# A change to a kernel

A Trainium2 kernel in raw Bass. Each change is traced through the code before it is run; then its result is given, and at the end why.

## The inputs

From the reference program:

~~~python
D_MODEL = 2048
BATCH = 1
SEQ = 128
DEPTH = 4
DEC_BATCH = 1
DEC_SEQ = 256
PAST_LEN = 128
GRID_W = 64
N_MIXERS = 3
N_A = (DEPTH + 2) // 3
N_B = (DEPTH + 1) // 3
N_C = DEPTH // 3
NORM_EPS = 1e-6
MLA_HEADS = 16
QK_NOPE = 128
QK_ROPE = 64
V_HEAD = 128
KV_LORA = 512
MLA_WIDTH = MLA_HEADS * V_HEAD
MLA_NQ = MLA_HEADS * (QK_NOPE + QK_ROPE)
MLA_IN = MLA_NQ + KV_LORA + QK_ROPE + MLA_WIDTH
ROPE_BASE = 10000.0
Q_BLOCK = 128
S5_WIDTH = D_MODEL
S5_GROUP = 16
S5_GROUPS = S5_WIDTH // S5_GROUP
S5_STATE = 64
DT_MIN = 1e-3
DT_MAX = 1e-1
GLA_HEADS = 4
GLA_DK = D_MODEL // 2 // GLA_HEADS
GLA_DV = D_MODEL // GLA_HEADS
GATE_RANK = 16
GATE_NORM = 16.0
GLA_CHUNK = 64
GLA_NK = GLA_HEADS * GLA_DK
GLA_NV = GLA_HEADS * GLA_DV
GLA_IN = 2 * GLA_NK + 2 * GLA_NV + 2 * GATE_RANK
kernel_name = "hybrid_diffusion_mla_s5_gla_step"
~~~

The reference program's inputs, by name, type and shape:

~~~text
x_prompt: float32 [1, 128, 2048]
x_sample: float32 [1, 256, 2048]
cache_mla_ckv: float32 [1, 2, 128, 512]
cache_mla_krope: float32 [1, 2, 128, 64]
state_s5: float32 [1, 1, 2, 128, 64, 2]
state_gla: float32 [1, 1, 2, 4, 256, 512]
c: float32 [1, 2048]
c_ctx: float32 [2048]
ada_w: float32 [4, 2048, 6144]
ada_b: float32 [4, 6144]
norm_pre: float32 [4, 2048]
norm_post: float32 [4, 2048]
mla_w_in: float32 [2, 2048, 5696]
mla_kv_norm: float32 [2, 512]
mla_w_ukv: float32 [2, 512, 4096]
mla_w_out: float32 [2, 2048, 2048]
s5_w_in: float32 [1, 2048, 4096]
s5_a_re: float32 [1, 2, 128, 64]
s5_a_im: float32 [1, 2, 128, 64]
s5_log_dt: float32 [1, 2, 128]
s5_b_re: float32 [1, 2, 128, 64, 16]
s5_b_im: float32 [1, 2, 128, 64, 16]
s5_c_re: float32 [1, 2, 128, 16, 64]
s5_c_im: float32 [1, 2, 128, 16, 64]
s5_d: float32 [1, 2048]
s5_w_glu: float32 [1, 2048, 2048]
s5_b_glu: float32 [1, 2048]
s5_w_out: float32 [1, 2048, 2048]
gla_w_in: float32 [1, 2048, 6176]
gla_w_g2: float32 [1, 2, 16, 1024]
gla_b_g: float32 [1, 2, 1024]
gla_norm: float32 [1, 512]
gla_w_out: float32 [1, 2048, 2048]
~~~

## The kernel

This version passes the check below. Parts that the changes do not touch are left out, as marked.

~~~python
from contextlib import ExitStack
import numpy as np
import concourse.bass as bass
from concourse import mybir
ALU = mybir.AluOpType
ACT = mybir.ActivationFunctionType
AX = mybir.AxisListType
F32 = mybir.dt.float32
U32 = mybir.dt.uint32
F32R = mybir.dt.float32r
P = 128
D = 2048
# ... lines 13 to 20 left out
GC = 512
# ... lines 22 to 26 left out
SG, SC, SN, ST = 128, 16, 64, 8
SCH = TOK // ST
SCX = CTX // ST
GH, GDK, GDV, GRANK, GCH = 4, 256, 512, 16, 64
# ... lines 31 to 38 left out
HB, SLICE = 16, 752
# ... lines 40 to 62 left out
def layer_jobs(layers):
    jobs = []
    for l in layers:
        jobs += {
            0: [(f"q{l}", 8, 384), (f"ckv{l}", 1, GC), (f"krope{l}", 1, ROPE), (f"gate{l}", 4, GC), (f"ukv{l}", 2, GC),
                (f"out{l}", 4, GC)],
            1: [(f"{name}{l}", 4, GC) for name in ("u", "gate", "glu", "out")],
            2: [(f"glr{l}", 1, 2 * GRANK)] + [(f"{name}{l}", n, GC) for name, n in GLA_ORDER] + [(f"out{l}", 4, GC)],
        }[l % 3]
    return jobs
def banks_used(name):
    if name[:3] in ("ckv", "out") or name[0] == "v" or (name[0] == "q" and name[1:].isdigit()):
# ... lines 75 to 80 left out
def ada_after(layers):
    at, n = {}, ADA_START
    for l in layers:
        if l + 1 < DEPTH:
            hosts = {0: [("q", 8), ("ckv", 1), ("gate", 4), ("out", 3)], 1: [("u", 4), ("gate", 4), ("glu", 4)],
# ... lines 86 to 109 left out
def build(nc, ins, outs, consts, layers=range(DEPTH)):
    ctx = ExitStack()
    with ctx:
# ... lines 113 to 116 left out
        raw = sb("raw", [P, 4, 4, GC])
        with nc.sbuf_tensor("w_hi", [P, 2, 4, GC], F32R) as w_hi, nc.sbuf_tensor("w_lo", [P, 2, 4, GC], F32R) as w_lo:
            pass
        mrow = sb("mrow", [P, 8 * 2 * GC])
# ... lines 121 to 133 left out
        ADA_AFTER = ada_after(layers)
# ... lines 135 to 156 left out
        ada_used = sem("ada_used")
# ... lines 158 to 176 left out
        class Stages:
            def __init__(self, eng):
                self.eng, self.n = eng, 0
            def at(self, name):
                assert stage_names[self.n] == name, (stage_names[self.n], name)
                self.eng.drain().then_inc(stage_done, 1)
                self.n += 1
                self.eng.wait_ge(stage_done, 3 * self.n)
# ... lines 185 to 188 left out
        def chunk_landed(eng, name, g, s):
            r = RING[name, g, s]
            eng.wait_ge(landed[r % 4], 16 * (r // 4 + 1))
        def chunk_summed(eng, n):
            name, g, s = dense[n]
            if s == 3 and banks_used(name):
                eng.wait_ge(sums_ready, SUMS[name, g] + banks_used(name))
            else:
                eng.wait_ge(chunk_used, sum(k[2] < 3 or not banks_used(k[0]) for k in dense[:n + 1]))
        def raw_of(name, g, s):
            return raw[:, RING[name, g, s] % 4, :, :]
        def load_chunk(sp, name, g, s, src, cols):
            r = RING[name, g, s]
            if r >= 4:
                before, n, q = ring[r - 4]
                if before == "ada":
                    sp.wait_ge(ada_used, 4 * n + q + 1)
                else:
                    sp.wait_ge(lo_ready, chunk(before, n, q) + 1)
            nc.sync.dma_start(raw_of(name, g, s)[:, :, 0:cols], src).then_inc(landed[r % 4], 16)
        def load_ada(sp, a, s):
            wv = w["ada_w"][a // ADA_LAYER].rearrange("(s k p) n -> s p k n", k=4, p=P)
            col = (a % ADA_LAYER) * GC
            load_chunk(sp, "ada", a, s, wv[s, :, :, col:col + GC], GC)
        def load_part(sp, name, g, s, src, cols):
            load_chunk(sp, name, g, s, src, cols)
            if (name, g) in ADA_AFTER:
                load_ada(sp, ADA_AFTER[name, g], s)
        def load_job(sp, name, groups, weight, col0, cols=GC):
            load_parts(sp, name, weight, col0, cols, 0, 4 * groups)
        def load_parts(sp, name, weight, col0, cols, first, end):
            wv = weight.rearrange("(s k p) n -> s p k n", k=4, p=P)
# ... lines 221 to 227 stand in the diff
                for m in range(banks_used(name)):
                    if s == 0 and taken_before(name, g, m):
                        pe.wait_ge(bank_taken[m], taken_before(name, g, m))
                    if s == 0 and bank_wait:
                        bank_wait(m)
                    for k in range(4):
                        kt = 4 * s + k
                        first, last = kt == 0, kt == KT - 1
                        if tiles is not None:
                            width = tiles[m]
                            at = sum(tiles[:m])
                            for n, (wp, hp) in enumerate(((w_hi, hT_hi), (w_hi, hT_lo), (w_lo, hT_hi))):
                                mm = nc.tensor.matmul(banks[m][0:width, 0:TOK], wp[:, slot, k, at:at + width],
                                                      hp[:, kt, :], start=(first and n == 0), stop=(last and n == 2))
                        else:
                            for n, (hp, wp) in enumerate(((hT_hi, w_hi), (hT_hi, w_lo), (hT_lo, w_hi))):
                                mm = nc.tensor.matmul(banks[m][:, 0:cols], hp[:, kt, m * P:(m + 1) * P],
                                                      wp[:, slot, k, 0:cols],
                                                      start=(first and n == 0), stop=(last and n == 2))
                    if s == 3:
# ... lines 248 to 253 stand in the diff
                    between(s)
        def pe_ada_part(pe, a, s):
            if s == 0 and a and a - 1 not in ADA_TURNED_APART:
                pe_ada_turn(pe, a - 1)
            chunk_landed(pe, "ada", a, s)
            for k in range(4):
                at = 2 * (4 * s + k)
                mm = nc.tensor.matmul(banks[4][32 * k:32 * k + 32, :], silu_pad[:, at:at + 32], raw_of("ada", a, s)[:, k, :],
                                      start=(s == 0), stop=(s == 3), skip_group_check=True)
            mm.then_inc(ada_used, 1)
        def pe_ada(pe, a):
            for s in range(4):
                pe_ada_part(pe, a, s)
        def pe_ada_turn(pe, a):
            pe.wait_ge(ada_copied, a + 1)
            if a - 1 in ADA_READ:
                pe.wait_ge(ada_turned, a + ada_reads(a))
            for j in range(4):
                at = 8 * (a % ADA_LAYER) + 2 * j
                nc.tensor.matmul(banks[5][:, at:at + 2], ada_rows(a)[:, j * P:(j + 1) * P], ada_pick, start=True, stop=True)
            nc.tensor.drain().then_inc(ada_turned, 1)
        def ada_reads(a):
            return sum(r < a for r in ADA_READ)
        def ada_rows(a):
            at = [place for end, place in ((8, 6144), (21, 22240), (24, 12800), (32, 12288), (36, 19200), (48, 12928)) if a < end]
            return view(at[0], GC)
        def act_ada(a):
            nc.scalar.wait_ge(ada_used, 4 * (a + 1))
            if a == ADA_START:
                nc.scalar.wait_ge(x_saved, 16)
            act_copy(ada_rows(a), banks[4][:, :])
            nc.scalar.drain().then_inc(ada_copied, 1)
# ... lines 286 to 293 left out
        def split_chunk(eng, name, g, s):
            cols = [j[2] for j in jobs if j[0] == name][0]
            n = chunk(name, g, s)
            raw_ = raw_of(name, g, s)
            if cols == 384:
                parts = [(slice(0, 256), 0, NOPE), (slice(256, 384), NOPE, NOPE + ROPE)]
                src = raw_[:, :, 0:cols].rearrange("p k (h n) -> p k h n", h=2)
                pick = lambda to, out, a, b: (to[:, n % 2, :, out].rearrange("p k (h n) -> p k h n", h=2), src[:, :, :, a:b])
            elif cols == ROPE:
                parts = [(slice(d * ROPE, (d + 1) * ROPE), 0, ROPE) for d in range(2)]
                pick = lambda to, out, a, b: (to[:, n % 2, :, out], raw_[:, :, a:b])
            else:
                parts = [(slice(0, cols), 0, cols)]
                pick = lambda to, out, a, b: (to[:, n % 2, :, out], raw_[:, :, a:b])
            if eng == "act":
                chunk_landed(nc.scalar, name, g, s)
                if n >= 2:
                    chunk_summed(nc.scalar, n - 2)
                for part in parts:
                    dst, src_ = pick(w_hi, *part)
                    nc.scalar.activation(dst, src_, ACT.Copy)
                nc.scalar.drain().then_inc(hi_ready, 1)
            else:
                nc.vector.wait_ge(hi_ready, n + 1)
                for part in parts:
                    dst, src_ = pick(w_lo, *part)
                    nc.vector.tensor_tensor(dst, src_, pick(w_hi, *part)[0], ALU.subtract)
                nc.vector.drain().then_inc(lo_ready, 1)
        def split_next(eng, name, g):
# ... lines 323 to 345 stand in the diff
                act_ada(ADA_AFTER[name, groups - 1])
        def bank_ready(eng, name, g, m):
            eng.wait_ge(sums_ready, SUMS[name, g] + m + 1)
        def bank_free(eng, m):
            eng.drain().then_inc(bank_taken[m], 1)
        h_splits = {"act": 0, "dve": 0}
        def split_h(eng, quarters=range(4), h32=h32):
            for q in quarters:
                k = slice(4 * q, 4 * q + 4)
                h_splits[eng] += 1
                if eng == "act":
                    nc.scalar.activation(hT_hi[:, k, :], h32[:, k, :], ACT.Copy)
                    nc.scalar.drain().then_inc(h_hi_ready, 1)
                else:
                    nc.vector.wait_ge(h_hi_ready, h_splits[eng])
                    nc.vector.tensor_tensor(hT_lo[:, k, :], h32[:, k, :], hT_hi[:, k, :], ALU.subtract)
        def act_copy(out, in_):
            return nc.scalar.activation(out, in_, ACT.Copy)
        VEC = {"c_ctx": (0, 0), "c": (0, 16), "b_glu": (0, 32), "d": (0, 48), "norm_pre": (0, 64),
               "norm_post": (1, 0), "gla_b_g": (1, 64), "ada0": (2, 0), "ada1": (3, 0)}
        rows_v = view(6656, 4, P)
        def vec(name, at=0, n=16):
            tile_, col = VEC[name]
# ... lines 369 to 432 left out
                for k in range(8 * half, 8 * half + 8):
                    for t in range(NT):
                        nc.tensor.transpose(banks[k % 8][:, t * P:(t + 1) * P], xn[:, t, k * P:(k + 1) * P],
                                            ident[:, :])
                st.at(f"norm{l}.turned{half}")
                st.at(f"norm{l}.copied{half}")
            st.at(f"norm{l}.split")
        def pe_spread_gate(pe, l):
            pe.wait_ge(gates_ready, parked(l))
            for c in range(2):
                for k in range(KT):
                    nc.tensor.matmul(banks[c * 4 + k // 4][:, (k % 4) * P:(k % 4 + 1) * P],
                                     G_small[:, k, c:c + 1].broadcast_to([P, P]), ident[:, :],
                                     start=True, stop=True)
        def pe_out(pe, st, l):
            st.at(f"out{l}.gate_copied")
            def last_turned(s):
                if l == 0 and s == 0:
                    pe_ada_turn(pe, 23)
            for g in range(4):
                group_sums(pe, f"out{l}", g, None, between=last_turned if g == 3 else None)
            st.at(f"out{l}.projected")
            st.at(f"out{l}.stats")
# ... lines 456 to 470 stand in the diff
            if l == 0:
                pe_ada_turn(pe, 20)
            st.at(f"mix{l}.projected")
            st.at(f"mix{l}.kv_rstd")
            st.at(f"mix{l}.kv_normed")
            for kt in range(4):
                for t in range(4):
                    nc.tensor.transpose(banks[kt][:, t * P:(t + 1) * P], ckv_sb[:, t, kt * P:(kt + 1) * P], ident[:, :])
            nc.tensor.transpose(banks[4][:, TOK:KEYS], kr_sb[:, 3, :], ident[:, :])
            nc.tensor.transpose(banks[4][:, 0:ROPE], krT[0:ROPE, 0:CTX], ident[0:ROPE, 0:ROPE])
            st.at(f"mix{l}.kv_transposed")
            st.at(f"mix{l}.kv_copied")
            for j in range(9):
                src = qr[:, j, CTX:TOK] if j < 8 else krT[:, CTX:TOK]
                nc.tensor.matmul(banks[j // 2][:, (j % 2) * LAT:(j % 2 + 1) * LAT], swap_t, src, start=True, stop=True)
            st.at(f"mix{l}.rotated")
            st.at(f"mix{l}.roped")
            pe_attention(pe, st, l)
        def seen(t):
            return (0, CTX) if t == 0 else (CTX, KEYS)
        kv_ready = sem("kv_ready")
        kv_copied = sem("kv_copied")
        scores_ready = sem("scores_ready")
# ... lines 494 to 498 left out
        def split_pair(eng, l, pair):
            if pair < 8:
                split_chunk(eng, f"ukv{l}", pair // 4, pair % 4)
            else:
                split_next(eng, f"ukv{l}", 1)
        def score_bank(h, t):
            return banks[2 * (h % 2) + (t == 2)][:, 384:512] if t == 0 else banks[2 * (h % 2) + (t == 2)][:, 0:384]
        def copy_piece(eng, l, pair, j):
            unit, copy = {"act": (nc.scalar, act_copy), "dve": (nc.vector, nc.vector.tensor_copy)}[eng]
            if j % 2 != (eng == "dve"):
# ... lines 509 to 585 left out
        def act_program(act):
# ... lines 587 to 593 left out
            for a in range(ADA_START):
                act_ada(a)
# ... lines 596 to 601 left out
            split_next("act", None, 0)
# ... lines 603 to 622 left out
        def act_out(act, st, l):
# ... lines 624 to 626 left out
            def write(g):
                for t in range(NT):
                    bank_ready(nc.scalar, f"out{l}", g, t)
                    act_copy(o_sb[:, t, g * GC:(g + 1) * GC], banks[t][:, :])
                    nc.scalar.activation(sq_junk[:, t * GC:(t + 1) * GC], banks[t][:, :], ACT.Square,
                                         accum_out=ss_parts[:, t, g:g + 1])
                    bank_free(nc.scalar, t)
            stream("act", f"out{l}", write)
            st.at(f"out{l}.projected")
            st.at(f"out{l}.stats")
            nc.scalar.activation(rs, ss, ACT.Sqrt, scale=1.0 / D, bias=eps_c)
            st.at(f"out{l}.rstd")
            if l != layers[-1]:
                for t in range(NT):
                    act.wait_ge(x_added, NT * (parked(l) - 1) + t + 1)
                    nc.scalar.activation(sq_junk, x[:, t, :], ACT.Square, accum_out=ss[:, t:t + 1])
                    nc.scalar.drain()
            st.at(f"out{l}.added")
        def act_mla(act, st, l):
            def q_write(g):
                for m in range(2):
                    bank_ready(nc.scalar, f"q{l}", g, m)
                    act_copy(qn[:, 2 * g + m, :], banks[m][:, 0:TOK])
                    bank_free(nc.scalar, m)
# ... lines 651 to 657 stand in the diff
                    act.wait_ge(s5_w_stored, 16 * HB)
                    act.wait_ge(s5_k_done, HB)
                    act.wait_ge(s5_k_stored, 16 * ST * HB)
                    for n in range(2):
                        act.wait_ge(s5_ca_stored[n], 16 * HB)
                for t in range(NT):
# ... lines 664 to 670 stand in the diff
                    bank_ready(nc.scalar, f"gate{l}", g, m)
                    nc.scalar.activation(gateT[:, 4 * g + m, :], banks[m][:, 0:TOK], ACT.Silu)
                    bank_free(nc.scalar, m)
            stream("act", f"gate{l}", gate_write)
            for t in range(NT):
                nc.scalar.activation(qn_junk, ckv_sb[:, t, :], ACT.Square, accum_out=ss[:, t:t + 1])
                nc.scalar.drain()
            nc.scalar.activation(rs, ss, ACT.Sqrt, scale=1.0 / LORA, bias=eps_c)
            st.at(f"mix{l}.projected")
            st.at(f"mix{l}.kv_rstd")
            st.at(f"mix{l}.kv_normed")
            st.at(f"mix{l}.kv_transposed")
            for kt in range(4):
                act_copy(ckv_hi[:, kt, :], banks[kt][:, :])
                nc.scalar.drain().then_inc(ckv_hi_ready, 1)
            st.at(f"mix{l}.kv_copied")
            st.at(f"mix{l}.rotated")
            st.at(f"mix{l}.roped")
            base = 16 * nth(l)
            def exps(h):
                act.wait_ge(maxes_ready, base + h + 1)
                for t in range(3):
                    a, b = seen(t)
# ... lines 694 to 713 left out
        def dve_program(dve):
# ... lines 715 to 728 left out
            split_next("dve", None, 0)
# ... lines 730 to 758 left out
        def dve_out(dve, st, l):
# ... lines 760 to 765 left out
            stream("dve", f"out{l}", None, last_read)
# ... lines 767 to 780 left out
        def dve_mla(dve, st, l):
            def q_write(g):
# ... lines 783 to 785 left out
            def prepare(g, s):
                if l == 0:
                    dve_s5_prepare(dve, 4 * g + s - 1)
                    if (g, s) == (5, 1):
                        dve_ada(11, ((0, 32, 48),))
            stream("dve", f"q{l}", q_write, prepare)
            stream("dve", f"ckv{l}", None, lambda g, s: prepare(8, s))
# ... lines 793 to 797 left out
            stream("dve", f"krope{l}", krope_write)
            stream("dve", f"gate{l}")
# ... lines 800 to 930 left out
        def pe_gla(pe, st, l):
# ... lines 932 to 952 left out
            def turning(h):
                def between(s):
                    if s < 2:
                        pe_turn_o(pe, h, 2 * s)
                        pe_turn_o(pe, h, 2 * s + 1)
                return between
            group_sums(pe, f"glr{l}", 0, [2 * GRANK])
            group_sums(pe, f"qa{l}", 0, [P] * 4, between=qa_between)
            group_sums(pe, f"ka{l}", 0, [P] * 4, between=ka_between)
            for g in range(2):
                group_sums(pe, f"va{l}", g, None)
            pe_unit(pe, l, 0)
            group_sums(pe, f"r0_{l}", 0, [P] * 4, bank_wait=after_unit(0))
            pe_unit(pe, l, 1)
            group_sums(pe, f"r1_{l}", 0, [P] * 4, bank_wait=after_unit(1), between=turning(0))
            group_sums(pe, f"qb{l}", 0, [P] * 4, between=turning(1))
            group_sums(pe, f"kb{l}", 0, [P] * 4)
            for g in range(2):
                group_sums(pe, f"vb{l}", g, None)
            pe_unit(pe, l, 2)
            group_sums(pe, f"r2_{l}", 0, [P] * 4, bank_wait=after_unit(2))
            pe_unit(pe, l, 3)
            group_sums(pe, f"r3_{l}", 0, [P] * 4, bank_wait=after_unit(3), between=turning(2))
# ... lines 976 to 1052 left out
        def act_gla(act, st, l):
            def qk_write(name, which, h):
                def write(g):
# ... lines 1056 to 1061 left out
                return write
            def v_write(name):
                def write(g):
# ... lines 1065 to 1068 left out
                return write
            def r_write(h):
                def write(g):
# ... lines 1072 to 1076 left out
                return write
# ... lines 1078 to 1084 left out
            def decays(h, d):
# ... lines 1086 to 1091 left out
                late = g_kd[d][:, :, :, sh * GCH:(sh + 1) * GCH]
                nc.scalar.activation(late, late, ACT.Exp, scale=S)
# ... lines 1094 to 1096 left out
            def head_decays(h, group):
                def between(g, s):
                    if g == group and s == 2:
                        decays(h, 0)
                    if g == group and s == 3:
                        decays(h, 1)
                return between
# ... lines 1104 to 1114 left out
            stream("act", f"glr{l}")
            stream("act", f"qa{l}", qk_write("qa", 0, 0))
            stream("act", f"ka{l}", qk_write("ka", 1, 0), ka_between)
            stream("act", f"va{l}", v_write("va"), va_between)
            act_unit(act, 0)
            stream("act", f"r0_{l}", r_write(0), head_decays(1, 0))
            act_unit(act, 1)
            stream("act", f"r1_{l}", r_write(1))
            stream("act", f"qb{l}", qk_write("qb", 0, 2))
            stream("act", f"kb{l}", qk_write("kb", 1, 2))
            stream("act", f"vb{l}", v_write("vb"), head_decays(2, 1))
            act_unit(act, 2)
            stream("act", f"r2_{l}", r_write(2), head_decays(3, 0))
            act_unit(act, 3)
            stream("act", f"r3_{l}", r_write(3))
# ... lines 1130 to 1150 left out
        def dve_gla(dve, st, l):
# ... lines 1152 to 1157 left out
            def qk_write(name, which, h):
                def write(g):
# ... lines 1160 to 1165 left out
                return write
            def v_write(name):
                def write(g):
# ... lines 1169 to 1171 left out
                return write
# ... lines 1173 to 1200 left out
            def exponents(h, d):
                b, _, tiles = halves(h, d)
# ... lines 1203 to 1207 left out
                late = g_kd[d][:, :, :, sh * GCH:(sh + 1) * GCH].rearrange("p t j c -> p j t c")
                v.tensor_tensor(late, b[:, :, tiles, sh, edge:edge + 1].broadcast_to([P, 2, 2, GCH]), b[:, :, tiles, sh, :], ALU.subtract)
                v.drain().then_inc(g_cum_ready, 1)
            def decayed(h, d):
                _, k, tiles = halves(h, d)
# ... lines 1213 to 1222 left out
                v.tensor_tensor(kd[:, :, :, sh, :], kd[:, :, :, sh, :], k[:, :, tiles, sh, :], ALU.mult)
# ... lines 1224 to 1227 left out
                v.tensor_tensor(kd[:, :, :, fh, :], g_kda[d][:, :, tiles, :],
                                dn[:, :, tiles, sh:sh + 1].broadcast_to([P, 2, 2, GCH]), ALU.mult)
# ... lines 1230 to 1235 left out
            def prepare(h, s):
                if s == 2:
                    exponents(h, 0)
                if s == 3:
                    decayed(h, 0)
                    exponents(h, 1)
                if s == 4:
                    decayed(h, 1)
# ... lines 1244 to 1259 left out
            def va_between(g, s):
# ... lines 1261 to 1273 left out
                if g == 1:
                    prepare(0, s)
            stream("dve", f"glr{l}", glr_write)
            stream("dve", f"qa{l}", qk_write("qa", 0, 0), qa_between)
            stream("dve", f"ka{l}", qk_write("ka", 1, 0), ka_between)
            stream("dve", f"va{l}", v_write("va"), va_between)
            dve_unit(dve, 0)
            stream("dve", f"r0_{l}", None, lambda g, s: prepare(1, s))
            dve_unit(dve, 1)
            stream("dve", f"r1_{l}", None, lambda g, s: gate(0, s - 1) if s < 3 else None)
            stream("dve", f"qb{l}", qk_write("qb", 0, 2), lambda g, s: gate(1, s - 1) if s < 3 else None)
            stream("dve", f"kb{l}", qk_write("kb", 1, 2))
            stream("dve", f"vb{l}", v_write("vb"), lambda g, s: prepare(2, s) if g == 1 else None)
            dve_unit(dve, 2)
            stream("dve", f"r2_{l}", None, lambda g, s: prepare(3, s))
            dve_unit(dve, 3)
            stream("dve", f"r3_{l}", None, lambda g, s: gate(2, s - 1) if s < 3 else None)
# ... lines 1291 to 1369 left out
        bcp = scratch[:, 0:HB * SLICE].rearrange("p (b n) -> p b n", b=HB)
# ... lines 1371 to 1406 left out
        bc_dram = nc.dram_tensor("s5_slices_dram", (P, HB, SLICE), F32, kind="Internal").ap()
        wbt_dram = nc.dram_tensor("s5_in_dram", (16, P, 2048), F32, kind="Internal").ap()
        ca_dram = nc.dram_tensor("s5_out_dram", (HB, P, 2, 2, 4, 128), F32, kind="Internal").ap()
        k_dram = nc.dram_tensor("s5_k_dram", (HB, ST, SC, 8, 128), F32, kind="Internal").ap()
# ... lines 1411 to 1423 left out
        FILL_C, FILL_POW, FILL_B = 0, 8, 12
# ... lines 1425 to 1428 left out
        def pe_s5_fills(pe, a):
            for f in FILL_AFTER[a]:
# ... lines 1431 to 1439 left out
                if f < FILL_POW:
                    r, d, k = f // 4, f // 2 % 2, f % 2
                    for t in range(8):
                        for g2 in range(2):
                            cols = ident[:, :].rearrange("p (a h q) -> p a h q", h=2, q=SC)[:, :, g2, :]
                            mm = nc.tensor.matmul(bank[g2 * 64:(g2 + 1) * 64, t * 64:(t + 1) * 64], rowc[:, r, d, 8 * k + t, :], cols,
# ... lines 1446 to 1455 left out
        def take_b(eng, copy, f):
            eng.wait_ge(fill_ready, f + 1)
            r, q = (f - FILL_B) // 4, 4 * ((f - FILL_B) % 4)
            got = fill_bank(f)[:, :].rearrange("p (a d b g) -> p a d b g", a=4, d=2, b=HB)
# ... lines 1460 to 1483 left out
        def dve_s5_fills(dve):
            v = nc.vector
            for f in range(FILL_POW, FILL_B):
                dve.wait_ge(fill_ready, f + 1)
                r, late, bank = (f - FILL_POW) // 2, (f - FILL_POW) % 2, fill_bank(f)
                if late:
# ... lines 1490 to 1495 left out
                got = bank[:, :].rearrange("p (m d b g) -> p m d b g", m=4, d=2, b=HB)
                for d in range(2):
                    for at, n in ((POWERS_IN, 7), (POWERS_OUT, 8)):
# ... lines 1499 to 1501 left out
                        m = min(4, n - 4 * late)
                        to = to[:, 4 * late:4 * late + m] if up else to[:, ::-1][:, 4 * late:4 * late + m]
# ... lines 1504 to 1529 left out
        def dve_s5_poles(dve):
# ... lines 1531 to 1570 left out
            v.tensor_tensor(f_re, tr, a_re, ALU.mult)
            v.tensor_tensor(tp[:, 0:P], pr[:, 1, 1, :], a_im, ALU.mult)
            v.tensor_tensor(f_im, pr[:, 1, 1, :], a_re, ALU.mult)
            v.tensor_tensor(tp[:, P:2 * P], tr, a_im, ALU.mult)
            v.drain()
            v.tensor_tensor(f_re, f_re, tp[:, 0:P], ALU.add)
            v.tensor_tensor(f_im, f_im, tp[:, P:2 * P], ALU.subtract)
            v.drain()
            v.tensor_tensor(f_re, f_re, den, ALU.mult)
            v.tensor_tensor(f_im, f_im, den, ALU.mult)
            v.drain()
            for lo, n in ((1, 1), (1, 2), (1, 4)):
                by = n
                def pow_(r, k0, k):
                    return pr[:, r, k0:k0 + k, :]
                def rep_(r):
                    return pr[:, r, by:by + 1, :].broadcast_to([P, n, P])
                cmul(pow_(0, n + 1, n), pow_(1, n + 1, n), pow_(0, 1, n), pow_(1, 1, n), rep_(0), rep_(1),
                     tp[:, 0:n * P].rearrange("p (k n) -> p k n", k=n))
            v.drain().then_inc(powers_ready, 1)
            dve.wait_ge(b_rows_in, 16 * 2)
            fb = [f.unsqueeze(2).broadcast_to([P, P, SC]) for f in (f_re, f_im)]
            rb = [rowb[:, r, :].rearrange("p (n q) -> p n q", q=SC) for r in range(2)]
# ... lines 1594 to 1611 stand in the diff
            if n % 2 and n < 2 * HB:
                dve_s5_out_weights(dve, n // 2)
            elif n % 2 == 0 and n < 2 * HB:
                dve_s5_in_weights(dve, n // 2)
        def powered(out, t, hb, at, factors, n, d):
            whole = bc[hb % 2]
            f = whole[:, factors + 128 * d:factors + 128 * d + 128].rearrange("p (a q) -> p a q", q=SC)
            f = f.unsqueeze(2).broadcast_to([P, 8, n, SC])
            for r, to in enumerate((out, t)):
                first = at + 8 * n * d + 4 * n * r
                powers = whole[:, first:first + 4 * n].unsqueeze(1).unsqueeze(3).broadcast_to([P, 2, 4 * n, SC])
                nc.vector.tensor_tensor(to, powers, f, ALU.mult)
        def dve_s5_in_weights(dve, hb):
            v = nc.vector
            if hb == 0:
                dve.wait_ge(x_saved, 16)
                v.memset(bd, 0.0)
                v.memset(signs[:, 0:1], 1.0)
                v.memset(signs[:, 1:2], -1.0)
            dve.wait_ge(bc_in[hb % 2], 16 * (hb // 2 + 1))
            if hb:
                dve.wait_ge(s5_turned, 4 * hb)
            v.drain()
# ... lines 1635 to 1644 left out
                last = v.tensor_tensor(im, im, t[:, 0], ALU.add)
            last.then_inc(s5_w_ready, 1)
        def dve_s5_out_weights(dve, hb):
            v = nc.vector
            if hb >= 2:
                dve.wait_ge(s5_ca_stored[hb % 2], 16 * 2 * (hb // 2))
            v.drain()
            ca_ = [ca[hb % 2][:, d, :, :, :].rearrange("p r g (j q) -> p (r g) j q", q=SC) for d in range(2)]
            for d in range(2):
                powered(ca_[d][:, :, 1 - d:9 - d, :], s5_t[d].rearrange("p (a j q) -> p a j q", a=8, q=SC),
                        hb, POWERS_OUT, 256, 8, d)
                at = 256 + 128 * d
                v.tensor_tensor(ca[hb % 2][:, d, :, :, 128 * d:128 * d + SC],
                                bc[hb % 2][:, at:at + 128].rearrange("p (r g q) -> p r g q", r=2, g=4),
                                signs.unsqueeze(2).unsqueeze(3).broadcast_to([P, 2, 4, SC]), ALU.mult)
            v.drain()
            for d in range(2):
                t = s5_t[d].rearrange("p (r g n) -> p r g n", r=2, g=4)
                re, im = [ca[hb % 2][:, d, r, :, SC - 16 * d:144 - 16 * d] for r in range(2)]
                v.tensor_tensor(re, re, t[:, 1], ALU.subtract)
                last = v.scalar_tensor_tensor(out=im, in0=im, scalar=-1.0, in1=t[:, 0], op0=ALU.mult, op1=ALU.subtract)
            last.then_inc(s5_c_ready, 1)
        def dve_s5_kernels(dve, hb):
# ... lines 1668 to 1676 stand in the diff
                    for r in range(2):
                        at = (2 * d + r) * P
                        mm = nc.tensor.transpose(banks[6 + g % 2][:, at:at + P], wb[:, d, r, g, :], ident[:, :])
                mm.then_inc(s5_turned, 1)
        def pe_s5_kernels(pe, hb):
            pe.wait_ge(s5_c_ready, hb + 1)
            pe.wait_ge(s5_bd_ready, hb + 1)
            if hb:
                pe.wait_ge(s5_k_done, hb)
            for d, q0, c0 in ((1, 1, 0), (0, 0, 112)):
                for r in range(2):
                    for g in range(4):
                        mm = nc.tensor.matmul(banks[3][32 * g:32 * g + 32, c0:c0 + 128], bd[:, d, r, g, :],
# ... lines 1690 to 1697 stand in the diff
                act_copy(wbt[:, g, :, :, :].rearrange("p h c n -> p c h n"),
                         banks[6 + g % 2][:, :].rearrange("p (c h n) -> p c h n", c=4, h=2)).then_inc(s5_turned_copied, 1)
        def act_s5_blocks(act, hb):
            act.wait_ge(bc_in[hb % 2], 16 * (hb // 2 + 1))
            act.wait_ge(s5_w_ready, hb + 1)
            for g2 in range(2):
                rows = slice(64 * g2, 64 * g2 + 64)
                cp = act_copy(bd.rearrange("p d r g n -> p (d r g) n")[rows, :, 16 * g2:16 * g2 + 16],
                              bc[hb % 2][rows, 0:256].rearrange("p (a q) -> p a q", q=SC))
            cp.then_inc(s5_bd_ready, 1)
        def act_s5_kernels(act, hb):
            act.wait_ge(s5_k_ready, hb + 1)
            if hb:
                act.wait_ge(s5_k_stored, 16 * ST * hb)
            act_copy(kw.rearrange("p (a n) -> p a n", a=2)[:, :, 0:112], banks[3][:, 0:256].rearrange("p (a n) -> p a n", a=2)[:, :, 0:112])\
                .then_inc(s5_k_copied, 1)
        def pool_load_slice(hb):
            nc.gpsimd.dma_start(bc[hb % 2], bc_dram[:, hb, :]).then_inc(bc_in[hb % 2], 16)
        def pool_s5_slices(pool):
            for eng in ("act", "dve"):
                pool.wait_ge(fill_taken[eng], FILL_TAKER.count(eng))
            nc.gpsimd.dma_start(bc_dram.rearrange("p b n -> p (b n)"), scratch[:, 0:HB * SLICE]).then_inc(bc_stored, 16)
            pool.wait_ge(bc_stored, 16)
            for hb in range(2):
# ... lines 1722 to 1727 stand in the diff
                                        ca[hb % 2][:, d, :, :, q0 * SC:q0 * SC + 128].rearrange("p r g n -> p (r g) n"))\
                        .then_inc(s5_ca_stored[hb % 2], 16)
# ... lines 1730 to 1737 stand in the diff
            pool.wait_ge(s5_w_stored, 16 * HB)
            pool.wait_ge(s5_k_stored, 16 * ST * HB)
            for n in range(2):
                pool.wait_ge(s5_ca_stored[n], 16 * HB)
        def pool_s5_kernels(pool, hb):
            pool.wait_ge(s5_k_done, hb + 1)
            for j in range(ST):
                nc.gpsimd.dma_start(k_dram[hb, j].rearrange("q g n -> g q n"), kw[:, (7 - j) * SC:(7 - j) * SC + 128])\
                    .then_inc(s5_k_stored, 16)
        hs = [view(at, 50, 2, 2, 32) for at in (6400, 0)]
        s5_gateT = view(0, KT, TOK)
        s5_uT = view(6144, KT, TOK)
        SCE = SCH + 2
        s5_u = view(12800, SG, SCE)
        s5_z = view(12800, KT, TOK)
        s5_gate_back = view(6400, KT, TOK)
        scan_t = view(19200, 2, 2, 2, 64)
        st_rows = view(22272, 256)
        st_out = st_rows
        spare = view(20224, 2048)
        wk = [spare] + [hT_words[:, n * 2048:(n + 1) * 2048] for n in range(3)]
        cak = [v_.rearrange("p (d r g n) -> p d r g n", d=2, g=4, r=2)
               for v_ in (x_words[:, 0:2048], x_words[:, 2048:4096], x_words[:, 4096:6144], spare)]
# ... lines 1761 to 1818 left out
        def sp_s5(sp, l):
            sp.wait_ge(x_saved, 16 * parked(l))
            for k in range(16):
                if k == 0:
                    sp.wait_ge(s5_w_stored, 16 * HB)
# ... lines 1824 to 1828 left out
            for k in range(16):
                if k == 0:
                    sp.wait_ge(s5_k_stored, 16 * ST * HB)
                    for n in range(2):
                        sp.wait_ge(s5_ca_stored[n], 16 * HB)
# ... lines 1834 to 1842 left out
        def pe_s5(pe, st, l):
            for name in ("u", "gate"):
                for g in range(4):
                    group_sums(pe, f"{name}{l}", g, [P] * 4)
# ... lines 1847 to 1868 left out
            for g in range(4):
                group_sums(pe, f"glu{l}", g, [P] * 4)
# ... lines 1871 to 1930 left out
        def act_s5(act, st, l):
# ... lines 1932 to 1937 left out
            stream("act", f"u{l}", u_write)
# ... lines 1939 to 1944 left out
            stream("act", f"gate{l}", gate_write)
# ... lines 1946 to 1974 left out
            stream("act", f"glu{l}", glu_write)
# ... lines 1976 to 2019 left out
        def dve_s5(dve, st, l):
# ... lines 2021 to 2027 left out
            stream("dve", f"u{l}", u_write)
            v.drain().then_inc(u_evacuated, 1)
            stream("dve", f"gate{l}")
# ... lines 2031 to 2052 left out
            stream("dve", f"glu{l}")
# ... lines 2054 to 2115 left out
        def sp_program(sp):
# ... lines 2117 to 2119 left out
            for l in layers:
                j = l // 3
                if l % 3 == 0:
                    w_in = w["mla_w_in"][j]
                    load_job(sp, f"q{l}", 8, w_in, 0, 2 * (NOPE + ROPE))
                    load_job(sp, f"ckv{l}", 1, w_in, NQ)
# ... lines 2126 to 2128 left out
                    for pair in range(8):
                        load_part(sp, f"ukv{l}", pair // 4, pair % 4, uk[:, :, pair * GC:(pair + 1) * GC], GC)
                    load_job(sp, f"out{l}", 4, w["mla_w_out"][j], 0)
                if l % 3 == 1:
                    load_job(sp, f"u{l}", 4, w["s5_w_in"][j], 0)
                    load_job(sp, f"gate{l}", 4, w["s5_w_in"][j], D)
                    load_parts(sp, f"glu{l}", w["s5_w_glu"][j], 0, GC, 0, 2)
                    sp_s5(sp, l)
                    load_parts(sp, f"glu{l}", w["s5_w_glu"][j], 0, GC, 2, 16)
                    load_job(sp, f"out{l}", 4, w["s5_w_out"][j], 0)
                if l % 3 == 2:
                    w_in = w["gla_w_in"][j]
                    load_job(sp, f"glr{l}", 1, w_in, 2 * GH * GDK + 2 * D, 2 * GRANK)
                    for pair, name in enumerate("ab"):
                        load_job(sp, f"q{name}{l}", 1, w_in, pair * GC)
                        load_job(sp, f"k{name}{l}", 1, w_in, GH * GDK + pair * GC)
                        load_job(sp, f"v{name}{l}", 2, w_in, 2 * GH * GDK + 2 * pair * GC)
                        for h in (2 * pair, 2 * pair + 1):
                            load_job(sp, f"r{h}_{l}", 1, w_in, 2 * GH * GDK + D + h * GC)
# ... lines 2148 to 2171 left out
~~~

## The check

Each version is built for the chip and then run in the instruction-level simulator with its race detector on. The run must end, and the outputs must be finite and agree with the reference within bounds. A version can fail by a data race, a semaphore race, a deadlock, NaN or inf, wrong values, a read of memory that it has not written, or a refusal by the build. The simulator fills memory that was never written with NaN and refuses most reads of bytes that still belong to an earlier tile.

## Change 1, to the kernel above

~~~diff
--- before.py
+++ after.py
@@ -221,7 +221,7 @@
             for n in range(first, end):
                 g, s = n // 4, n % 4
                 load_part(sp, name, g, s, wv[s, :, :, col0 + g * cols:col0 + (g + 1) * cols], cols)
-        def group_sums(pe, name, g, tiles, cols=GC, bank_wait=None, between=None):
+        def group_sums(pe, name, g, tiles, cols=GC, bank_wait=None, between=None, ahead=None):
             for s in range(4):
                 pe.wait_ge(lo_ready, chunk(name, g, s) + 1)
                 slot = chunk(name, g, s) % 2
@@ -248,6 +248,8 @@
                         mm.then_inc(sums_ready, 1)
                 if s < 3:
                     mm.then_inc(chunk_used, 1)
+                if ahead:
+                    ahead(s)
                 if (name, g) in ADA_AFTER:
                     pe_ada_part(pe, ADA_AFTER[name, g], s)
                 if between:
@@ -323,23 +325,20 @@
             n = chunk(name, g, 3) + 1 if name else 0
             if n < len(dense):
                 split_chunk(eng, *dense[n])
-        def stream(eng, name, write=None, between=None):
+        def stream(eng, name, write=None, between=None, ahead=None):
             groups = [j[1] for j in jobs if j[0] == name][0]
             for g in range(groups):
-                split_chunk(eng, name, g, 1)
-                if eng == "act" and (name, g - 1) in ADA_AFTER:
-                    act_ada(ADA_AFTER[name, g - 1])
-                if between:
-                    between(g, 1)
-                split_chunk(eng, name, g, 2)
-                if between:
-                    between(g, 2)
-                split_chunk(eng, name, g, 3)
-                if between:
-                    between(g, 3)
-                split_next(eng, name, g)
-                if between:
-                    between(g, 4)
+                for s in range(1, 5):
+                    if ahead:
+                        ahead(g, s)
+                    if s < 4:
+                        split_chunk(eng, name, g, s)
+                    else:
+                        split_next(eng, name, g)
+                    if s == 1 and eng == "act" and (name, g - 1) in ADA_AFTER:
+                        act_ada(ADA_AFTER[name, g - 1])
+                    if between:
+                        between(g, s)
                 if write:
                     write(g)
             if eng == "act" and (name, groups - 1) in ADA_AFTER:
@@ -456,15 +455,17 @@
             st.at(f"out{l}.rstd")
             st.at(f"out{l}.added")
         def pe_mla(pe, st, l):
-            def prepare(g):
-                def between(s):
-                    pe_s5_prepare(pe, 4 * g + s)
+            def ahead(g):
+                return (lambda s: pe_s5_ahead(pe, 4 * g + s)) if l == 0 else None
+            def between(g):
+                def step(s):
+                    pe_s5_between(pe, 4 * g + s)
                     if (g, s) == (4, 0):
                         pe_ada_turn(pe, 11)
-                return between if l == 0 else None
+                return step if l == 0 else None
             for g in range(8):
-                group_sums(pe, f"q{l}", g, [P] * 3, between=prepare(g))
-            group_sums(pe, f"ckv{l}", 0, None, between=prepare(8))
+                group_sums(pe, f"q{l}", g, [P] * 3, between=between(g), ahead=ahead(g))
+            group_sums(pe, f"ckv{l}", 0, None, between=between(8), ahead=ahead(8))
             group_sums(pe, f"krope{l}", 0, [P])
             for g in range(4):
                 group_sums(pe, f"gate{l}", g, [P] * 4)
@@ -651,7 +652,10 @@
             def prepare(g, s):
                 if l == 0:
                     act_s5_prepare(act, 4 * g + s - 1)
-            stream("act", f"q{l}", q_write, prepare)
+            def ahead(g, s):
+                if l == 0:
+                    act_s5_ahead(act, 4 * g + s - 1)
+            stream("act", f"q{l}", q_write, prepare, ahead)
             act.wait_ge(x_saved, 16 * parked(l))
             def ckv_write(g):
                 if l == 0:
@@ -664,7 +668,7 @@
                     bank_ready(nc.scalar, f"ckv{l}", g, t)
                     act_copy(ckv_sb[:, t, :], banks[t][:, :])
                     bank_free(nc.scalar, t)
-            stream("act", f"ckv{l}", ckv_write, lambda g, s: prepare(8, s))
+            stream("act", f"ckv{l}", ckv_write, lambda g, s: prepare(8, s), lambda g, s: ahead(8, s))
             stream("act", f"krope{l}")
             def gate_write(g):
                 for m in range(4):
@@ -1594,18 +1598,24 @@
             bb = [bbar[:, r, :].rearrange("p (n q) -> p n q", q=SC) for r in range(2)]
             cmul(bb[0], bb[1], fb[0], fb[1], rb[0], rb[1], bb_t)
             v.drain().then_inc(bbar_ready, 1)
-        def pe_s5_prepare(pe, n):
+        def pe_s5_ahead(pe, n):
             if n % 2 and n < 2 * HB:
-                pe_s5_turn(pe, n // 2)
+                pe_s5_turn(pe, n // 2, 0)
+        def pe_s5_between(pe, n):
+            if n % 2 and n < 2 * HB:
+                pe_s5_turn(pe, n // 2, 1)
             elif n % 2 == 0 and 2 <= n <= 2 * HB:
                 pe_s5_kernels(pe, n // 2 - 1)
+        def act_s5_ahead(act, n):
+            if n % 2 == 0 and 2 <= n <= 2 * HB:
+                act_s5_turned(act, n // 2 - 1, 0)
         def act_s5_prepare(act, n):
             if n % 2 and 3 <= n <= 2 * HB + 1:
                 act_s5_kernels(act, n // 2 - 1)
             if n % 2 and n < 2 * HB:
                 act_s5_blocks(act, n // 2)
             elif n % 2 == 0 and 2 <= n <= 2 * HB:
-                act_s5_turned(act, n // 2 - 1)
+                act_s5_turned(act, n // 2 - 1, 1)
         def dve_s5_prepare(dve, n):
             if n % 2 and 3 <= n <= 2 * HB + 1:
                 dve_s5_kernels(dve, n // 2 - 1)
@@ -1668,9 +1678,9 @@
             dve.wait_ge(s5_k_copied, hb + 1)
             nc.vector.scalar_tensor_tensor(out=kw[:, 112:128], in0=diag, scalar=vec("d", hb, 1), in1=banks[3][:, 112:128],
                                            op0=ALU.mult, op1=ALU.add).then_inc(s5_k_done, 1)
-        def pe_s5_turn(pe, hb):
+        def pe_s5_turn(pe, hb, late):
             pe.wait_ge(s5_w_ready, hb + 1)
-            for g in range(4):
+            for g in (2 * late, 2 * late + 1):
                 if 4 * hb + g >= 2:
                     pe.wait_ge(s5_turned_copied, 4 * hb + g - 1)
                 for d in range(2):
@@ -1690,8 +1700,8 @@
                                               ca[hb % 2][:, d, r, g, q0 * SC:q0 * SC + 128],
                                               start=(d == 1 and r == 0), stop=(d == 0 and r == 1), skip_group_check=True)
             mm.then_inc(s5_k_ready, 1)
-        def act_s5_turned(act, hb):
-            for g in range(4):
+        def act_s5_turned(act, hb, late):
+            for g in (2 * late, 2 * late + 1):
                 act.wait_ge(s5_turned, 4 * hb + g + 1)
                 if hb and g == 0:
                     act.wait_ge(s5_w_stored, 16 * hb)
@@ -1722,6 +1732,8 @@
                 pool_load_slice(hb)
         def pool_s5_prepare(pool):
             for hb in range(HB):
+                if hb:
+                    pool_s5_kernels(pool, hb - 1)
                 pool.wait_ge(s5_c_ready, hb + 1)
                 for d, q0 in ((0, 1), (1, 0)):
                     nc.gpsimd.dma_start(ca_dram[hb, :, d].rearrange("p r g n -> p (r g) n"),
@@ -1730,8 +1742,6 @@
                 if hb + 2 < HB:
                     pool.wait_ge(s5_bd_ready, hb + 1)
                     pool_load_slice(hb + 2)
-                if hb:
-                    pool_s5_kernels(pool, hb - 1)
                 pool.wait_ge(s5_turned_copied, 4 * hb + 4)
                 nc.gpsimd.dma_start(wbt_dram[hb], wbt.rearrange("p g h c n -> p (g h c n)")).then_inc(s5_w_stored, 16)
             pool_s5_kernels(pool, HB - 1)
~~~

### Trace

1. Hunks in order.
   - `group_sums`: new `ahead(s)` call after the `chunk_used` increment, before `pe_ada_part`.
   - `stream`: rolled into `for s in range(1, 5)`, with `ahead(g, s)` before each split.
   - `pe_mla`: `prepare` becomes `ahead` and `between` (n = 4g+s).
   - `act_mla`: `ahead` passed for q and ckv (n = 4g+s-1).
   - `pe_s5_*`, `act_s5_*`: turns and copies of slice hb are cut into g = 0,1 and g = 2,3 (banks 6, 7; `s5_turned`, `s5_turned_copied`, `wbt`, `wb`).
   - Pool: `pool_s5_kernels(hb-1)` moves to the top of iteration hb (`kw`, `s5_k_done`, `s5_k_stored`).

2. Does the rolled `stream` change other callers? Old order for s=1: split, `act_ada`, `between(g,1)`. For 2 and 3: split, between. Then `split_next`, `between(g,4)`. The loop gives the same, with `act_ada` still gated by `s == 1`. `write` and `between` keep their positions, and `ahead` defaults to None. Printed callers are unaffected.

3. Names and closures. `ahead(g)` in `pe_mla` returns a lambda or None; `step` does the turn or kernels, then `pe_ada_turn(pe, 11)` at (4,0). Both bind g as a parameter, so no late binding occurs. Printed callers of `pe_s5_turn` and `act_s5_turned` all pass `late`. Layer 3 gets None on PE, and ACT's `if l == 0` guards it.

4. Is every half done once? PE: odd n < 32 runs late=0 in ahead and late=1 in between, hb = n//2 = 0..15. ACT: even n from 2 to 32 runs hb = n//2-1 = 0..15, late=0 before the split of chunk n+1, late=1 after. n=32 falls in ckv s=1, where `lambda g, s: ahead(8, s)` gives 32. Totals are 64 increments of each semaphore, as before.

5. First trips, as a deadlock question. PE n=1: chunk 1 summed, `chunk_used` raised, then ahead waits `s5_w_ready >= 1`. DVE raises this at its step 0 (`dve_s5_in_weights(0)`, after lo of chunk 1). PE turns g=0 into bank 6, g=1 into bank 7 with no copy wait (`4 * hb + g >= 2` is false). Then between: g=2 waits `s5_turned_copied >= 1`, g=3 waits 2. ACT raises these in step n=2 ahead, before the split of chunk 3. ACT reaches it after step 1: split chunk 2 (needs chunk 0 summed), then `act_s5_blocks(0)`, needing `s5_w_ready >= 1`. Neither needs PE beyond chunk 1. ACT's ahead waits `s5_turned` 1, 2, raised by PE ahead(1). PE then finishes its late half.

6. Could PE's ada part between the halves block? At n=1 it waits for the landed ada chunk. A ring load waits for an occupant four entries earlier, either an earlier `lo_ready` or an earlier `ada_used`. With one ada per chunk, ada of chunk n waits for ada of chunk n-2, which PE ran before. At s=0 `pe_ada_turn(a-1)` waits `ada_copied`, raised by ACT at step 4g after the split of chunk 4g+1. That split needs chunk 4g-1 summed. ACT's ahead at 4g needs PE ahead(4g-1), already past. ACT's `act_ada` needs all four ada parts of group g-1; the last comes after PE ahead(4g-1), whose copy wait is met at ACT step 4g-2. No cycle appears.

7. Middle trip, hb=5. PE ahead(11): `s5_w_ready >= 6` from DVE step 10; g=0 waits copied >= 19, g=1 waits 20, from ACT late half of slice 4 at step 10 after split 11. PE had to sum chunk 11 first, so split 11 is done; ACT's late half needs turned 19, 20 from PE between(9). ACT ahead(12): turned 21, 22, and for g=0 `s5_w_stored >= 80`, Pool's store of slice 4. Pool iteration 4 needs `s5_k_done >= 4` (DVE step 9), `s5_c_ready >= 5` (DVE step 9), `s5_bd_ready >= 5` (ACT step 9), copied >= 20 (ACT step 10). All precede ACT step 12.

   DVE step 9 itself: `dve_s5_kernels(3)` waits `s5_k_copied >= 4`, ACT step 9, which waits `s5_k_ready >= 4` from PE n=8. PE reaches n=8 without ACT step 12. Nothing points forward.

8. DVE side: `dve_s5_in_weights(6)` at step 12 waits `s5_turned >= 24`, from PE between(11). That needs copied 21 and 22 from ACT ahead(12), which precedes the split of chunk 13. DVE step 12 starts with lo of chunk 13, needing exactly that split. The order is consistent.

9. Is bank 6 or 7 overwritten while ACT reads it? g writes bank 6+g%2 after `s5_turned_copied >= 4hb+g-1`, the copy of the turn two back. The increment is attached to the ACT copy itself, thus fired on completion. PE write against ACT read of the same bank stays ordered; the split keeps the g order 0,1,2,3 on both engines.

10. Do the interleaved PE instructions use these banks? q sums use banks 0 to 2 (`[P] * 3`), kernels bank 3, ada bank 4, ada turn bank 5. So banks 6 and 7 are free during the early half.

11. `wbt`: ACT g=0 still waits for the prior store, and g=1..3 follow in program order. Pool stores after copied 4hb+4. `wb`: DVE rewrites only after all four turns. Both hold.

12. Pool move: could kernels at the head of iteration hb wait for something later in it? It waits `s5_k_done >= hb`, from DVE step 2hb+1, where `dve_s5_kernels(hb-1)` precedes `dve_s5_out_weights(hb)`. The next wait, `s5_c_ready >= hb+1`, comes from that second call. At hb=1: `s5_k_done >= 1` needs ACT kernels(0) at step 3, with no `s5_k_stored` wait (`if hb`). DVE's `out_weights(1)` needs no `s5_ca_stored` because hb < 2. At hb=2: `out_weights(2)` at step 5 waits `s5_ca_stored[0] >= 32`, issued in Pool iteration 0, with no kernels before it. At hb=3 it waits for iteration 1's stores, behind `s5_k_done >= 1` from DVE step 3. Closed.

13. Slice loads: slice hb+2 follows `s5_c_ready` and `s5_bd_ready` as before. `in_weights(2)` at DVE step 4 waits for iteration 0's load, which needs DVE step 1 only. Slice 3 at step 6 waits for iteration 1: `s5_k_done >= 1` and `s5_c_ready >= 2`, both DVE step 3.

14. Does storing `kw` earlier race? ACT rewrites `kw` only after `s5_k_stored >= 128*hb`; DVE's 16 columns follow `s5_k_copied`; the DMA follows `s5_k_done`. The Trainium skill says a partial DMA count proves nothing, but here waits ask for complete totals, and Pool's next eight copies follow a `s5_k_done` that itself follows ACT's full wait. No increment of a later batch can fill the count.

15. Last trip: PE n=31 turns slice 15; ACT ahead(32) and prepare(32) copy it; kernels(15) run at PE n=32, ACT and DVE n=33. Pool iteration 15 stores `wbt`, then `pool_s5_kernels(HB - 1)`. ACT's `ckv_write` waits come after step 35, so all producers have run.

16. Weighing: no new operands or space appear. The riskiest element is PE's wait in the late turn between chunks; it closes because ACT's `act_s5_turned(act, n // 2 - 1, 0)` runs before the next split and depends only on PE's early half. Uses of the renamed functions in the omitted lines cannot be seen. The forecast is a pass.

Verdict before the run: it passes the check (chance of passing: 92 in 100).

### Result

The version failed with a data race.

~~~text
PsumBankConflict: PSUM bank conflict (core 0): PE WRITE(bank4) and the earlier Activation READ(bank4) both use PSUM bank 4, partitions 0-31, and nothing orders them: the earlier instruction is Activation instruction #155 and engine PE is only synchronized with Activation instructions through #152.
Prior Instruction I-18651 : ACT Activation wait:S[ada_used]>=48 out=[dt.float32@arena_set+22240:[[22816, 128], [1, 512]]] in=[dt.float32@bank4_set:[[512, 128], [1, 512]], 0, 1, 0] func=ActivationFunctionType.Copy 
Current Instruction I-1570 :  PE Matmult wait:S[landed1]>=272 out=[dt.float32@bank4_set:[[512, 32], [1, 512]]] in=[dt.float32@raw_set+2048:[[8192, 128], [1, 512]], dt.float32@silu_pad_set:[[62, 128], [1, 32]]] start_tensor_calc=True stop_tensor_calc=False tile_size=(128, 32) tile_position=(0, 0) 
~~~

## Trying a fix

The Activation read waits `ada_used` >= 48, so it is `act_ada(11)`. The PE write waits `landed1` >= 272, ring entry 65, the load of ada 12's first part beside chunk 16. Ada 11 is turned separately at (4,0), after that part, so `pe_ada_part` likely skips `pe_ada_turn` and its `ada_copied` wait. Before the change, PE's turn at n=15 waited `s5_turned_copied` 29 and 30, which ACT raised after `act_ada(11)`. The new `ahead(g, s)` in `stream` raises both before it, so that accidental order is gone. Bank 4 needs its own order: a first part must wait for copy a-1 even where the turn stands elsewhere. `pe_ada_part` covers every such group, including those after 20 and 23; moving `act_ada` would leave the order accidental.

~~~diff
--- before.py
+++ after.py
@@ -256,6 +256,9 @@
                     between(s)
         def pe_ada_part(pe, a, s):
-            if s == 0 and a and a - 1 not in ADA_TURNED_APART:
-                pe_ada_turn(pe, a - 1)
+            if s == 0 and a:
+                if a - 1 in ADA_TURNED_APART:
+                    pe.wait_ge(ada_copied, a)
+                else:
+                    pe_ada_turn(pe, a - 1)
             chunk_landed(pe, "ada", a, s)
             for k in range(4):
~~~

PE now waits `ada_copied` >= 12 before overwriting bank 4, and ACT raises that count after draining the copy. ACT first needs PE's early half at n=15, Pool's earlier store and chunk 17's split, whose buffer needs chunk 15 summed; none needs ada 12. The next copy increment needs all of ada 12, so the count is ordered. Groups after 20 and 23 already waited in their separate turns. Unseen members of `ADA_TURNED_APART`, or another order lost with the split, are the remaining risk. Chance of passing: 88 in 100.

The patched version passed the check.

The run confirms that the direct `ada_copied` wait closes the reported race and uncovers no other; the patched version was not run on a chip. It is a cure that keeps both halves and the Pool move. Slice 7's kernels, which follow ada 12's first part on PE, wait for the copy again, as they did before the change. That the load is ada 12's, and that ada 11 is in `ADA_TURNED_APART`, rested on left-out lines.

## Why change 1 failed

The deciding rule, from the Trainium skill's PSUM page: a PE write and a ScalarE read in one bank and quadrant must be ordered. Before the change only a slice wait, meant for banks 6 and 7, did this. Overlap raises `PSUM_COLLISION`, and an early overwrite loses ada 11, so a run on the chip can give an error or wrong values, depending on timing (not run).

The trace in hindsight. Step 6 went wrong. It wrote "At s=0 `pe_ada_turn(a-1)` waits `ada_copied`" and dropped the condition `a - 1 not in ADA_TURNED_APART`. The explicit `pe_ada_turn(pe, 11)` at (4, 0) hinted at an exception, and `group_sums` calls `pe_ada_part` before `between`, so that turn comes too late to guard bank 4.

Step 10 then looked at bank 4 only to show that banks 6 and 7 are free, never against ACT's own read of it. Comparing where ACT makes the early copies, before or after `act_ada` in the new `stream`, would have shown the lost order. Steps 7 and 8 followed such waits only for deadlock, not for what else they ordered.

Step 13 has a slip: slice 2's load does not need "DVE step 1 only", since Pool also waits for `s5_bd_ready` at 1 from ACT. It is also incomplete: slice 3's load also needs `s5_bd_ready` at 2 from ACT and iteration 0's `s5_turned_copied` at 4. Its conclusion is not shaken, since the patched version keeps that Pool order and passed. Step 16 has a slip too: from slice 1 on, ACT's early half does not depend "only on PE's early half", since its g=0 also waits for Pool's `s5_w_stored`, as step 7 had noted.

To carry over. When a change moves a semaphore's increments earlier on an engine, list every instruction that they used to follow and no longer do. For each one that conflicts with a later access of the waiting engine, in a PSUM bank and quadrant or in the same bytes of SBUF, find another wait that orders the two. Follow the exceptions to a guard, such as `ADA_TURNED_APART`, by hand.
